# A change to a kernel

A Trainium2 kernel in Tile. Each change is traced through the code before it is run; then its result is given, and at the end why.

## The inputs

From the reference program:

~~~python
D_MODEL = 1024
BATCH = 1
SEQ = 512
DEPTH = 2
N_A_LAYERS = DEPTH // 2
N_B_LAYERS = DEPTH - N_A_LAYERS
EPS = 1e-6
NEG_INF = -1e30
GDN_QK_HEADS = 8
GDN_V_HEADS = 16
GDN_HEAD_DIM = 128
GDN_QK_DIM = GDN_QK_HEADS * GDN_HEAD_DIM
GDN_V_DIM = GDN_V_HEADS * GDN_HEAD_DIM
GDN_CONV_DIM = 2 * GDN_QK_DIM + GDN_V_DIM
GDN_IN_DIM = GDN_CONV_DIM + GDN_V_DIM + 2 * GDN_V_HEADS
GDN_CONV_WIDTH = 4
GDN_CHUNK = 64
SWA_Q_HEADS = 16
SWA_KV_HEADS = 4
SWA_GROUP = SWA_Q_HEADS // SWA_KV_HEADS
SWA_HEAD_DIM = 64
SWA_WINDOW = 128
SWA_BLOCK = 128
REL_BUCKETS = 32
REL_MAX_DISTANCE = 128
D_FF = 2816
FFN_CONV_WIDTH = 3
kernel_name = 'hybrid_gdn_swa_yoco'
_drawn_inputs = setup_inputs
def setup_inputs(seed: int = 0) -> dict:
    key = jax.random.key(seed)
    ks = jax.random.split(key, 24)
    f32 = jnp.float32
    def nrm(k, shape, scale):
        return jax.random.normal(k, shape, f32) * scale
    def gain(k, shape):
        return 1.0 + 0.02 * jax.random.normal(k, shape, f32)
    dt = jnp.exp(jax.random.uniform(ks[5], (N_A_LAYERS, GDN_V_HEADS), f32,
                                    minval=math.log(1e-3), maxval=math.log(1e-1)))
    return {
        'x': nrm(ks[0], (BATCH, SEQ, D_MODEL), 1.0),
        'a_norm_w': gain(ks[1], (N_A_LAYERS, D_MODEL)),
        'a_w_in': nrm(ks[2], (N_A_LAYERS, D_MODEL, GDN_IN_DIM), D_MODEL ** -0.5),
        'a_conv_w': nrm(ks[3], (N_A_LAYERS, GDN_CONV_WIDTH, GDN_CONV_DIM), GDN_CONV_WIDTH ** -0.5),
        'a_a_log': jnp.log(jax.random.uniform(ks[4], (N_A_LAYERS, GDN_V_HEADS), f32,
                                              minval=1.0, maxval=16.0)),
        'a_dt_bias': dt + jnp.log(-jnp.expm1(-dt)),
        'a_out_norm_w': gain(ks[6], (N_A_LAYERS, GDN_HEAD_DIM)),
        'a_w_out': nrm(ks[7], (N_A_LAYERS, GDN_V_DIM, D_MODEL), GDN_V_DIM ** -0.5),
        'kv_norm_w': gain(ks[8], (D_MODEL,)),
        'w_kv': nrm(ks[9], (D_MODEL, 2 * SWA_KV_HEADS * SWA_HEAD_DIM), D_MODEL ** -0.5),
        'b_norm_w': gain(ks[10], (N_B_LAYERS, D_MODEL)),
        'b_w_q': nrm(ks[11], (N_B_LAYERS, D_MODEL, SWA_Q_HEADS * SWA_HEAD_DIM), D_MODEL ** -0.5),
        'b_sinks': nrm(ks[12], (N_B_LAYERS, SWA_Q_HEADS), 0.5),
        'b_w_o': nrm(ks[13], (N_B_LAYERS, SWA_Q_HEADS * SWA_HEAD_DIM, D_MODEL),
                     (SWA_Q_HEADS * SWA_HEAD_DIM) ** -0.5),
        'rel_bias_table': nrm(ks[14], (REL_BUCKETS, SWA_Q_HEADS), 0.5),
        'ffn_norm_w': gain(ks[15], (DEPTH, D_MODEL)),
        'ffn_w_up': nrm(ks[16], (DEPTH, D_MODEL, 2 * D_FF), D_MODEL ** -0.5),
        'ffn_conv_w': nrm(ks[17], (DEPTH, FFN_CONV_WIDTH, 2 * D_FF), FFN_CONV_WIDTH ** -0.5),
        'ffn_conv_b': nrm(ks[18], (DEPTH, 2 * D_FF), 0.02),
        'ffn_w_down': nrm(ks[19], (DEPTH, D_FF, D_MODEL), D_FF ** -0.5),
        'final_norm_w': gain(ks[20], (D_MODEL,)),
    }
def setup_inputs(seed=0):
    import zlib
    import numpy as np
    out = dict(_drawn_inputs(seed))
    spreads = {}
    factors = {'a_out_norm_w': 4.357,
     'kv_norm_w': 8.0,
     'b_norm_w': 8.0,
     'b_sinks': 64.0,
     'ffn_norm_w': 2.879,
     'ffn_conv_b': 3.022,
     'final_norm_w': 8.722}
    for name, (base, spread) in spreads.items():
        noise = np.random.default_rng([zlib.crc32(name.encode()), seed]).standard_normal(out[name].shape)
        drawn = base * np.exp(spread * noise) if base else spread * noise
        out[name] = jnp.asarray(drawn.astype(out[name].dtype))
    for name, factor in factors.items():
        out[name] = (out[name] * factor).astype(out[name].dtype)
    return out
~~~

## The kernel

This version passes the check below. Parts that the changes do not touch are left out, as marked.

~~~python
from contextlib import ExitStack
import concourse.bass as bass
import concourse.tile as tile
from concourse import mybir
from concourse.masks import make_identity
from concourse._compat import with_exitstack
F32 = mybir.dt.float32
F32R = mybir.dt.float32r
BF16 = mybir.dt.bfloat16
AF = mybir.ActivationFunctionType
ALU = mybir.AluOpType
AX = mybir.AxisListType
PSUM = bass.MemoryType.PSUM
DRAM = bass.MemoryType.DRAM
P = 128
T = 512
NC = T // P
D = 1024
KD = D // P
EPS = 1e-6
NEG = -1e30
HQK = 8
# ... lines 23 to 28 stand in the diff
    tc: tile.TileContext,
    x,
    a_norm_w,
    a_w_in,
# ... lines 33 to 52 left out
):
    nc = tc.nc
    V, S, G, PE, SP = nc.vector, nc.scalar, nc.gpsimd, nc.tensor, nc.sync
    cp = ctx.enter_context(tc.tile_pool(name="const", bufs=1))
    dp = ctx.enter_context(tc.tile_pool(name="scratch", bufs=1, space=DRAM))
    cnt = [0]
    def nm(s):
        cnt[0] += 1
        return f"{s}_{cnt[0]}"
# ... lines 62 to 76 stand in the diff
        st = wpool.tile([P, 8, 256], F32, tag="stage", bufs=2, name=nm("stage"))
        SP.dma_start(
            st[:, :kt, :],
            w[r0 : r0 + kt * P, c0 : c0 + 256].rearrange("(k p) c -> p k c", p=P),
        )
        return st
    def cast(st, kt, half, m=P):
        hi = wpool.tile([P, 8, P], F32R, tag="whi", bufs=3, name=nm("whi"))
        lo = wpool.tile([P, 8, P], F32R, tag="wlo", bufs=3, name=nm("wlo"))
        src = st[:, :kt, half * P : half * P + m]
        S.copy(hi[:, :kt, :m], src)
        V.tensor_tensor(lo[:, :kt, :m], src, hi[:, :kt, :m].bitcast(F32), op=ALU.subtract)
        return hi, lo
# ... lines 90 to 98 stand in the diff
    def split_scaled(src, col, hi, lo):
        S.activation(hi[:], src, AF.Identity, scale=col)
# ... lines 101 to 107 stand in the diff
    make_identity(nc, ident[:])
    identr = const([P, P], F32R, s="identr")
    S.copy(identr[:], ident[:])
    ones = const([P, P], s="ones")
    V.memset(ones[:], 1.0)
    epsc = const([P, 1], s="eps")
    V.memset(epsc[:], EPS)
    onec = ones[:, 0:1]
# ... lines 116 to 122 stand in the diff
            SP.dma_start(st[r : r + k, :], ap)
            r += k
        ps = bank("g")
        PE.transpose(ps[:, :n], st[:n, :], ident[:n, :n])
        t = const([P, n], s=s)
        V.tensor_copy(t[:], ps[:, :n])
        return t
    norm_c = columns(
# ... lines 131 to 136 left out
        ],
        128,
        "normc",
    )
# ... lines 141 to 147 stand in the diff
        V.reciprocal(r[:], r[:])
        V.tensor_scalar(xs[c][:], xs[c][:], r[:, 0:1], None, op0=ALU.mult)
    xh, xl = [], []
    for k in range(KD):
# ... lines 152 to 158 stand in the diff
    win = a_w_in[0]
    QKV = 2 * HQK * P + HV * P
    gst = wpool.tile([P, 8, 256], F32, tag="stage", bufs=2, name=nm("gst"))
    G.memset(gst[:, :, 0:48], 0.0)
    c_b = QKV + HV * P
    SP.dma_start(gst[:, :, 0:16], win[:, c_b : c_b + 16].rearrange("(k p) c -> p k c", p=P))
    SP.dma_start(gst[:, :, 32:48], win[:, c_b + 16 : c_b + 32].rearrange("(k p) c -> p k c", p=P))
    gw = cast(gst, KD, 0, m=48)
    gps = bank("d")
    mm3(gps[:48, :], gw, KD, xh, xl, m=48)
    cw_c = columns([a_conv_w[0].rearrange("j (r c) -> (j r) c", c=P)], 128, "cwc")
    gp16 = const([48, 2], s="gp16")
    SP.dma_start(gp16[32:48, 0:1], a_a_log.rearrange("a h -> h a"))
    SP.dma_start(gp16[32:48, 1:2], a_dt_bias.rearrange("a h -> h a"))
# ... lines 173 to 187 stand in the diff
    for c in range(NC):
        cs = slice(c * P, (c + 1) * P)
        V.tensor_tensor_scan(R[32:48, cs], ones[32:48, 0:P], sp_r[32:48, cs], 0.0, op0=ALU.mult, op1=ALU.add)
    for c in range(NC):
        cs = slice(c * P, (c + 1) * P)
# ... lines 193 to 202 stand in the diff
    G.memset(sk[:], 0.0)
    G.affine_select(sk[:], sk[:], pattern=[[-1, 16]], compare_op=ALU.not_equal, fill=1.0, base=0, channel_multiplier=1)
# ... lines 205 to 227 stand in the diff
    beta_t, gc_t, gd_t = hc(gt[:, :, 0:16]), hc(gt[:, :, 32:48]), hc(gt[:, :, 64:80])
    ngc = const([P, 16, NC], s="ngc")
    V.tensor_scalar(ngc[:], gc_t, -1.0, None, op0=ALU.mult)
    egc = const([P, 16, NC], s="egc")
    S.activation(egc[:], gc_t, AF.Exp)
    negegc = const([P, 16, NC], s="negegc")
    V.tensor_scalar(negegc[:], egc[:], -1.0, None, op0=ALU.mult)
    egd = const([P, 16, NC], s="egd")
    S.activation(egd[:], gd_t, AF.Exp)
    gl16 = const([P, 16, NC], s="gl16")
# ... lines 238 to 251 stand in the diff
    nk = const([P, 8, NC], s="nk")
    rk2 = const([P, 8, NC], s="rk2")
    brk = const([P, 16, NC], s="brk")
    kap = const([P, 16, NC], s="kap")
# ... lines 256 to 287 stand in the diff
        V.tensor_scalar(
            sse[:, a, pr, :], pss[:, 0:8].rearrange("p (i c) -> p i c", i=2), EPS, None, op0=ALU.add
# ... lines 290 to 296 stand in the diff
        for i in range(2):
            hs = slice(4 * g + 2 * i, 4 * g + 2 * i + 2)
            V.tensor_tensor(
                brk[:, hs, :],
                beta_t[:, hs, :],
                rk2[:, 2 * g + i : 2 * g + i + 1, :].to_broadcast([P, 2, NC]),
                op=ALU.mult,
            )
            V.tensor_tensor(kap[:, hs, :], brk[:, hs, :], egd[:, hs, :], op=ALU.mult)
        nts, dts = [], []
        for i in range(2):
            kT = k2[i]
            pk = bank("g")
            for c in range(NC):
                cs = slice(c * P, (c + 1) * P)
                PE.matmul(pk[:, cs], kT[:, cs], kT[:, cs], start=True, stop=True)
            for j in range(2):
# ... lines 314 to 329 stand in the diff
                        nd[g, hh, :, b, :, :].rearrange("n s c -> s n c"),
# ... lines 331 to 387 stand in the diff
                tv,
                N[:, s, s + 1 : 32].unsqueeze(2).to_broadcast([64, n, m]),
                Tm[:, s : s + 1, 0:m].to_broadcast([64, n, m]),
                op=ALU.mult,
            )
            V.tensor_tensor(Tm[:, s + 1 : 32, 0:m], Tm[:, s + 1 : 32, 0:m], tv, op=ALU.subtract)
        SP.dma_start(td[g].rearrange("h n b s c -> (h n b) s c"), Tm[:])
        for b in range(4):
            bs = slice(32 * b, 32 * b + 32)
            SP.dma_start(
                Xg[bs, :, :].rearrange("p h (n j) -> p (h n) j", n=NC)[:, :, bs],
# ... lines 399 to 548 stand in the diff
        for j in range(2):
            V.scalar_tensor_tensor(
                fs[:, :, j, :],
                sse[:, 1, 2 * g : 2 * g + 2, :],
                P * EPS,
                fs[:, :, j, :],
                op0=ALU.mult,
                op1=ALU.add,
            )
        S.activation(f_c[:, hs, :], f_c[:, hs, :], AF.Sqrt)
        V.reciprocal(f_c[:, hs, :], f_c[:, hs, :])
    def z_group(g):
        for i in range(2):
            st = load_stage(win, 0, 8, QKV + 512 * g + 256 * i)
            for j in range(2):
                h = 4 * g + 2 * i + j
# ... lines 565 to 614 stand in the diff
        SP.dma_start(x3, x[0, :, m * P : (m + 1) * P].rearrange("(c p) e -> p c e", p=P))
# ... lines 616 to 624 stand in the diff
            m = 2 * m2 + j
            ps = bank("d")
# ... lines 627 to 638 stand in the diff
                V.tensor_tensor(acc[:], acc[:], sq[:], op=ALU.add)
        return acc
    def rstd_rows(h):
        acc = square_sum(h)
        ps = bank("g")
        PE.matmul(ps[:], ones[:], acc[:], start=True, stop=True)
        r = r2("rstd")
        S.activation(r[:], ps[:], AF.Sqrt, bias=epsc[:, 0:1], scale=1.0 / D)
        V.reciprocal(r[:], r[:])
        return r
    def normed(h, off):
# ... lines 650 to 656 stand in the diff
    def ffn(l, h, last=False):
        wup, wdn = ffn_w_up[l], ffn_w_down[l]
        uh, ul = normed(h, NFFN + 8 * l)
        rs = rstd_rows(h)
        def tap(j, t):
            i = j * 2 * NF + t
            return fcw[l][:, i : i + 1] if i < 128 else onw_c[:, 4 * l + i - 128 : 4 * l + i - 127]
        def up(w, t, tag):
# ... lines 665 to 668 left out
            acc = r2(tag)
            b = CB + 2 * NF * l + t
            S.activation(acc[:], u[:], AF.Identity, bias=norm_c[:, b : b + 1], scale=tap(2, t))
            for d in (1, 2):
                V.scalar_tensor_tensor(
                    acc[:, d:], u[:, : T - d], tap(2 - d, t), acc[:, d:], op0=ALU.mult, op1=ALU.add
                )
            return acc
        for t0, t1 in ((0, 12), (12, 22)):
            gh, gl = [], []
# ... lines 679 to 685 stand in the diff
                    b = up(cast(sv, 8, j), NF + t + j, "va")
                    V.tensor_tensor(b[:], a[:], b[:], op=ALU.mult)
                    split(b[:], gp[:, j, :], lp[:, j, :])
                    gh.append(gp[:, j, :])
                    gl.append(lp[:, j, :])
            ku = (t1 - t0) // 2
            for m2 in range(KD // 2):
                sts = [load_stage(wdn, (t0 + u * ku) * P, ku, 256 * m2) for u in range(2)]
                for j in range(2):
                    m = 2 * m2 + j
                    ps = bank("d")
# ... lines 697 to 703 stand in the diff
        wf = wpool.tile([P, D], F32, tag="whi", bufs=3, name=nm("wf"))
        SP.dma_start(wf[:], final_norm_w.rearrange("(a d) -> a d", a=1).to_broadcast([P, D]))
        acc = square_sum(h)
        ps = bank("g")
        for c in range(NC):
            PE.matmul(ps[:, c : c + 1], acc[:, c * P : (c + 1) * P], onec, start=True, stop=True)
# ... lines 710 to 712 left out
        for c in range(NC):
            for hf in range(2):
                pt = bank("d")
# ... lines 716 to 725 left out
    def bias_rows():
        SP.dma_start(sink[:], b_sinks[0:1, :].to_broadcast([P, 16]))
        V.tensor_scalar(nsink[:], sink[:], -1.0, None, op0=ALU.mult)
        oh_t = r2("u")
        SP.dma_start(oh_t[0:32, 0:P], onehot)
        SP.dma_start(oh_t[0:32, P : P + 16], rel_bias_table)
        rp = bank("d")
        PE.matmul(rp[0:16, 0:P], oh_t[0:32, P : P + 16], oh_t[0:32, 0:P], start=True, stop=True)
        rrow = r2("u")
# ... lines 735 to 746 stand in the diff
                G.memset(t[64:128, 0, :].bitcast(F32), 0.0)
        kxh, kxl = normed(h, NKV)
        rs = rstd_rows(h)
        for kv in range(2):
            st = load_stage(w_kv, 0, 8, 256 * kv)
            for i in range(2):
# ... lines 753 to 756 left out
                if kv == 0:
                    for j in range(2):
# ... lines 759 to 761 left out
                        hn_, hf_ = kbh[g][near, j, :], kbh[g][far, 1 - j, :]
                        S.copy(hn_, src)
                        S.copy(hf_, src)
                        V.tensor_tensor(kbl[g][near, j, :], src, hn_.bitcast(F32), op=ALU.subtract)
                        V.tensor_tensor(kbl[g][far, 1 - j, :], src, hn_.bitcast(F32), op=ALU.subtract)
                else:
# ... lines 768 to 779 stand in the diff
            if p % 2 == 0:
                stq[p // 2] = load_stage(b_w_q[0], 0, 8, 128 * p)
            bt = r2("u")
            b3 = bt[:].rearrange("p (j k) -> p j k", j=2)
            SP.dma_start(b3, toep[:, 2 * p : 2 * p + 2, 0:256])
            ps = bank("d")
# ... lines 786 to 788 left out
            qh, ql = r2("qh", F32R), r2("ql", F32R)
            split(qf[:], qh, ql)
            return qh, ql, b3
        def attend(p, qh, ql, b3):
            g = p // 2
            po = bank("p")
            for n in range(NC):
                ns = slice(n * P, (n + 1) * P)
                k0 = max(n - 1, 0) * P
                W = (n + 1) * P - k0
# ... lines 799 to 814 left out
                V.tensor_tensor(den, den, es, op=ALU.add)
                V.reciprocal(den, den)
                for j in range(2):
                    V.tensor_scalar(e3[:, j, :], e3[:, j, :], den[:, j : j + 1], None, op0=ALU.mult)
                pt = bank("g")
                nt = 2 * W // P
# ... lines 821 to 840 stand in the diff
        ah, al, at = [], [], []
        qs = [query(0), query(1)]
        for p in range(8):
            a, b = attend(p, *qs[p])
            ah.append(a)
            al.append(b)
            if p + 2 < 8:
                qs.append(query(p + 2))
        for m2 in range(KD // 2):
            st = load_stage(b_w_o[0], 0, 8, 256 * m2)
            for j in range(2):
# ... lines 852 to 861 stand in the diff
    "a_norm_w",
    "a_w_in",
    "a_conv_w",
# ... lines 865 to 884 left out
def kernel(**inputs):
# ... lines 886 to 896 left out
    for name in _INS + ["onehot"]:
        a = onehot if name == "onehot" else _np.ascontiguousarray(inputs[name])
        arrays[f"in_{name}_dram"] = a
        args.append(nc.dram_tensor(f"in_{name}_dram", a.shape, _mybir.dt.from_np(a.dtype), kind="ExternalInput").ap())
    for i, (shape, dtype) in enumerate(_OUTS):
        dt = _mybir.dt.from_np(_np.dtype(dtype))
        args.append(nc.dram_tensor(f"out_{i}_dram", shape, dt, kind="ExternalOutput").ap())
# ... lines 904 to 907 left out
~~~

## The check

Each version is built for the chip and then run in the instruction-level simulator with its race detector on. The run must end, and the outputs must be finite and agree with the reference within bounds. A version can fail by a data race, a semaphore race, a deadlock, NaN or inf, wrong values, a read of memory that it has not written, or a refusal by the build. The simulator fills memory that was never written with NaN and refuses most reads of bytes that still belong to an earlier tile. Tile gives a tile its slot at its first write; tiles of one tag take their slots in the order in which the code first writes them, while other ready work may be reordered; a deadlock over slots is found when the kernel is built.

## Change 1, to the kernel above

~~~diff
--- before.py
+++ after.py
@@ -23,6 +23,7 @@
 HV = 16
 DFF = 2816
 NF = DFF // P
+DBG = None
 @with_exitstack
 def kernel_body(
     ctx: ExitStack,
@@ -62,15 +63,31 @@
     wpool = ctx.enter_context(tc.tile_pool(name="weights", bufs=1, side="right"))
     psum = ctx.enter_context(tc.tile_pool(name="ps", bufs=1, space=PSUM))
     BANKS = {"d": 3, "g": 2, "s": 2, "p": 1}
-    scan_st, prep_st = ExitStack(), ExitStack()
-    cur = {
-        "scan": scan_st.enter_context(tc.tile_pool(name="scan", bufs=1, reuse_waits="tile")),
-        "rows": prep_st.enter_context(tc.tile_pool(name="prep", bufs=1, side="right", reuse_waits="tile")),
+    main = ctx.enter_context(tc.tile_pool(name="main", bufs=1))
+    PAIRS = {"sy": 4, "nt": 2, "kT": 2, "qT": 2, "at": 2, "ktok": 2, "vt": 2, "pz": 2, "m32": 1}
+    ROWS = {
+        "xh": 8,
+        "xl": 8,
+        "acc": 2,
+        "sz": 2,
+        "va": 2,
+        "dt": 4,
+        "ol": 1,
+        "zl": 1,
+        "rq": 2,
+        "S": 2,
+        "p6s": 1,
+        "gr": 1,
     }
-    def row(tag, bufs, dt=F32, n=T, pool="rows"):
-        return cur[pool].tile([P, n], dt, tag=tag, bufs=bufs, name=nm(tag))
+    def row(tag, dt=F32, n=T):
+        return main.tile([P, n], dt, tag=tag, bufs=ROWS[tag], name=nm(tag))
+    def pair(tag, dt=F32):
+        return main.tile([P, 2, T], dt, tag=tag, bufs=PAIRS[tag], name=nm(tag))
     def bank(tag):
         return psum.tile([P, T], F32, tag=tag, bufs=BANKS[tag], name=nm(tag))
+    def dbg(name, ap):
+        if DBG is not None and name in DBG:
+            SP.dma_start(DBG[name], ap)
     def const(shape, dt=F32, s="c"):
         return cp.tile(list(shape), dt, name=nm(s))
     def load_stage(w, r0, kt, c0):
@@ -90,9 +107,9 @@
     def mm3(ps, w, kt, xh, xl, first=True, last=True, m=P):
         hi, lo = w
         for k in range(kt):
-            PE.matmul(ps, hi[:, k, :m], xh[k][:], start=first and k == 0, stop=False)
+            PE.matmul(ps, hi[:, k, :m], xh[k], start=first and k == 0, stop=False)
             PE.matmul(ps, hi[:, k, :m], xl[k][:], start=False, stop=False)
-            PE.matmul(ps, lo[:, k, :m], xh[k][:], start=False, stop=last and k == kt - 1)
+            PE.matmul(ps, lo[:, k, :m], xh[k], start=False, stop=last and k == kt - 1)
     def split(src, hi, lo):
         S.copy(hi[:], src)
         V.tensor_tensor(lo[:], src, hi[:].bitcast(F32), op=ALU.subtract)
@@ -101,7 +118,7 @@
         V.scalar_tensor_tensor(lo[:], src, col, hi[:].bitcast(F32), op0=ALU.mult, op1=ALU.subtract)
     xs = []
     for c in range(NC):
-        xt = cur["scan"].tile([P, D], F32, tag="sy", bufs=4, name=nm("xt"))
+        xt = main.tile([P, D], F32, tag="sy", bufs=4, name=nm("xt"))
         SP.dma_start(xt[:], x[0, c * P : (c + 1) * P, :])
         xs.append(xt)
     ident = const([P, P], s="ident")
@@ -116,7 +133,7 @@
     warm = const([P, 1], s="warm")
     S.activation(warm[:], epsc[:], AF.Sqrt)
     def columns(parts, n, s):
-        st = row("acc", 2, n=P)
+        st = row("acc", n=P)
         r = 0
         for ap in parts:
             k = ap.shape[0]
@@ -141,7 +158,7 @@
     NA, NFFN, NKV, NB, CB = 0, 8, 24, 32, 40
     rx = []
     for c in range(NC):
-        junk = row("nt", 4, BF16, n=D, pool="scan")
+        junk = main.tile([P, D], F32, tag="nt", bufs=2, name=nm("junk"))
         r = const([P, 1], s="rx")
         S.activation(junk[:], xs[c], AF.Square, accum_out=r[:])
         S.activation(r[:], r[:], AF.Sqrt, bias=epsc[:, 0:1], scale=1.0 / D)
@@ -152,7 +169,7 @@
         ps = bank("g") if k % 2 else bank("s")
         for c in range(NC):
             PE.transpose(ps[:, c * P : (c + 1) * P], xs[c][:, k * P : (k + 1) * P], ident[:])
-        h, l = row("xh", 8, F32R), row("xl", 8, F32R)
+        h, l = row("xh", F32R), row("xl", F32R)
         split_scaled(ps[:], norm_c[:, NA + k : NA + k + 1], h, l)
         xh.append(h)
         xl.append(l)
@@ -173,15 +190,15 @@
     nega = const([48, 1], s="nega")
     S.activation(nega[32:48, :], gp16[32:48, 0:1], AF.Exp)
     V.tensor_scalar(nega[32:48, :], nega[32:48, :], -1.0, None, op0=ALU.mult)
-    R = row("sz", 2)
+    R = row("sz")
     G.memset(R[0:80, :], 0.0)
     dtb = gp16[32:48, 1:2]
-    sp_a = row("va", 2)
+    sp_a = row("va")
     S.activation(R[0:16, :], gps[0:16, :], AF.Sigmoid)
     S.activation(sp_a[32:48, :], gps[32:48, :], AF.Abs, bias=dtb)
     S.activation(sp_a[32:48, :], sp_a[32:48, :], AF.Exp, scale=-1.0)
     S.activation(sp_a[32:48, :], sp_a[32:48, :], AF.Ln, bias=ones[32:48, 0:1])
-    sp_r = row("va", 2)
+    sp_r = row("va")
     S.activation(sp_r[32:48, :], gps[32:48, :], AF.Relu, bias=dtb)
     V.tensor_tensor(sp_a[32:48, :], sp_a[32:48, :], sp_r[32:48, :], op=ALU.add)
     V.tensor_scalar(sp_r[32:48, :], sp_a[32:48, :], nega[32:48, 0:1], None, op0=ALU.mult)
@@ -193,10 +210,10 @@
         V.tensor_scalar(
             R[64:80, cs], R[32:48, cs], -1.0, R[32:48, c * P + P - 1 : c * P + P], op0=ALU.mult, op1=ALU.add
         )
-    gr = cur["scan"].tile([48, T], F32R, name="gr")
-    G.memset(gr[:].bitcast(F32), 0.0)
+    gr = row("gr", F32R)[0:48, :]
+    G.memset(gr.bitcast(F32), 0.0)
     S.copy(gr[0:16, :], R[32:48, :])
-    ghi2 = row("sz", 2, F32R)
+    ghi2 = row("sz", F32R)
     S.copy(ghi2[32:48, :], R[32:48, :])
     V.tensor_tensor(gr[32:48, :], R[32:48, :], ghi2[32:48, :].bitcast(F32), op=ALU.subtract)
     sk = const([48, 16], s="sk")
@@ -205,23 +222,23 @@
     G.affine_select(sk[:], sk[:], pattern=[[-1, 16]], compare_op=ALU.not_equal, fill=1.0, base=-32, channel_multiplier=1)
     skr = const([48, 16], F32R, s="skr")
     S.copy(skr[:], sk[:])
-    mneg = row("acc", 2)
+    mneg = row("acc", n=P)
     G.memset(mneg[:], 0.0)
     G.affine_select(
-        mneg[:].rearrange("p (c t) -> p c t", c=NC),
-        mneg[:].rearrange("p (c t) -> p c t", c=NC),
-        pattern=[[0, NC], [1, P]],
+        mneg[:],
+        mneg[:],
+        pattern=[[1, P]],
         compare_op=ALU.is_ge,
         fill=-(2.0**100),
         base=0,
         channel_multiplier=-1,
     )
-    mnegr = cur["scan"].tile([P, T], F32R, name="mnegr")
+    mnegr = const([P, P], F32R, s="mnegr")
     S.copy(mnegr[:], mneg[:])
     gtp = bank("g")
     for c in range(NC):
         PE.transpose(gtp[:, c * 80 : c * 80 + 80], R[0:80, c * P : (c + 1) * P], ident[0:80, 0:80])
-    gt = cur["scan"].tile([P, NC, 80], F32, name="gt")
+    gt = const([P, NC, 80], s="gt")
     S.copy(gt[:], gtp[:, 0 : NC * 80].rearrange("p (c r) -> p c r", c=NC))
     def hc(ap):
         return ap.rearrange("p c h -> p h c")
@@ -238,14 +255,12 @@
     V.tensor_tensor(gl16[:], gc_t, gd_t, op=ALU.add)
     egl = const([P, 16, NC], s="egl")
     S.activation(egl[:], gl16[:], AF.Exp)
-    def srow(tag, bufs, dt=F32, n=T):
-        return row(tag, bufs, dt, n, pool="scan")
-    Xg = cur["scan"].tile([P, 4, T], F32, name="Xg")
+    Xg = main.tile([P, 4, T], F32, tag="Xg", bufs=1, name="Xg")
     G.memset(Xg[:], 0.0)
-    m32 = cur["scan"].tile([P, T], F32, name="m32")
-    pz = cur["scan"].tile([P, T], F32, name="pz")
-    G.memset(m32[:], 0.0)
-    G.memset(pz[:], 0.0)
+    m32 = pair("m32")[:].rearrange("p h (n j) -> p (h n) j", n=NC)
+    pz = [pair("pz")[:].rearrange("p h (n j) -> p (h n) j", n=NC) for _ in range(2)]
+    for t in [m32] + pz:
+        G.memset(t, 0.0)
     sso = const([P, 16, NC], s="sso")
     f_c = const([P, 16, NC], s="fc")
     sse = const([P, 2, 8, NC], s="sse")
@@ -256,32 +271,33 @@
     nd = dp.tile([4, 4, NC, 4, 32, 32], F32, name="nd")
     td = dp.tile([4, 4, NC, 4, 32, 32], F32, name="td")
     od = dp.tile([8, P, NC, 256], F32, name="od")
+    zd = dp.tile([HV, P, T], F32, name="zd")
     yd = dp.tile([HV, P, T], F32, name="yd")
     fconv_rows = ffn_conv_w.rearrange("l j (r c) -> l (j r) c", c=P)
     onw_c = columns([fconv_rows[0, 128:132, :], fconv_rows[1, 128:132, :], a_out_norm_w], 9, "onwc")
     fcw = [columns([fconv_rows[l, 0:128, :]], 128, "fcw") for l in range(2)]
     def conv_silu(ps, t, o):
-        acc = row("acc", 2)
+        acc = row("acc")
         S.activation(acc[:], ps[:], AF.Identity, scale=cw_c[:, 96 + t : 97 + t])
         for d in range(1, 4):
             col = cw_c[:, 32 * (3 - d) + t : 32 * (3 - d) + t + 1]
             V.scalar_tensor_tensor(acc[:, d:], ps[:, : T - d], col, acc[:, d:], op0=ALU.mult, op1=ALU.add)
-        S.activation(o[:], acc[:], AF.Silu)
+        S.activation(o, acc[:], AF.Silu)
         return o
-    def proj_pair(c0, t0, alloc):
+    def proj_pair(c0, t0, out=None):
         st = load_stage(win, 0, 8, c0)
         res = []
         for i in range(2):
             w = cast(st, 8, i)
             ps = bank("d")
             mm3(ps[:], w, KD, xh, xl)
-            res.append(conv_silu(ps, t0 + i, alloc()))
+            res.append(conv_silu(ps, t0 + i, out[:, i, :] if out else row("va")[:]))
         return res
     def square_cols(lst, a, pr):
         pss = bank("g")
         for i, t in enumerate(lst):
-            sq = row("va", 2)
-            S.activation(sq[:], t[:], AF.Square)
+            sq = row("va")
+            S.activation(sq[:], t, AF.Square)
             for c in range(NC):
                 col = i * 4 + c
                 PE.matmul(pss[:, col : col + 1], sq[:, c * P : (c + 1) * P], onec, start=True, stop=True)
@@ -290,7 +306,7 @@
         )
     def prep_keys(g):
         pr = slice(2 * g, 2 * g + 2)
-        k2 = proj_pair(HQK * P + 256 * g, 8 + 2 * g, lambda: srow("kT", 4))
+        k2 = proj_pair(HQK * P + 256 * g, 8 + 2 * g, pair("kT"))
         square_cols(k2, 0, pr)
         V.reciprocal(rk2[:, pr, :], sse[:, 0, pr, :])
         S.activation(nk[:, pr, :], sse[:, 0, pr, :], AF.Sqrt)
@@ -314,16 +330,24 @@
                 hh = 2 * i + j
                 h = 4 * g + hh
                 ps = bank("g")
-                PE.matmul(ps[:], skr[:, h : h + 1].to_broadcast([48, P]), gr[:], start=True, stop=False)
-                PE.matmul(ps[:], identr[:], mnegr[:], start=False, stop=True)
-                dt = row("dt", 4)
+                PE.matmul(ps[:], skr[:, h : h + 1].to_broadcast([48, P]), gr, start=True, stop=False)
+                PE.matmul(
+                    ps[:].rearrange("p (c t) -> p c t", c=NC),
+                    identr[:],
+                    mnegr[:].unsqueeze(1).to_broadcast([P, NC, P]),
+                    start=False,
+                    stop=True,
+                )
+                dt = row("dt")
                 for c in range(NC):
                     cs = slice(c * P, (c + 1) * P)
                     S.activation(dt[:, cs], ps[:, cs], AF.Exp, bias=ngc[:, h, c : c + 1])
                 d3 = dt[:].rearrange("p (c t) -> p c t", c=NC)
                 V.tensor_tensor(d3, d3, brk[:, h, :].unsqueeze(2).to_broadcast([P, NC, P]), op=ALU.mult)
-                nt = srow("nt", 4)
-                V.tensor_tensor(nt[:], pk[:], dt[:], op=ALU.mult)
+                if j == 0:
+                    nts.append(pair("nt"))
+                nt = nts[i][:, j, :]
+                V.tensor_tensor(nt, pk[:], dt[:], op=ALU.mult)
                 for b in range(4):
                     bs = slice(32 * b, 32 * b + 32)
                     SP.dma_start(
@@ -331,57 +355,58 @@
                         nt[bs, :].rearrange("p (n c) -> p n c", n=NC)[:, :, bs],
                     )
                 dts.append(dt)
-                nts.append(nt)
         return k2, nts, dts
-    def prep_rest(g, k2, dts):
-        q2 = proj_pair(256 * g, 2 * g, lambda: srow("qT", 4))
+    def prep_queries(g):
+        q2 = proj_pair(256 * g, 2 * g, pair("qT"))
         square_cols(q2, 1, slice(2 * g, 2 * g + 2))
+        return q2
+    def prep_rest(g, k2, q2, dts):
         ktok, ats, vs = [], [], []
         for i in range(2):
             pq = bank("g")
             for c in range(NC):
                 cs = slice(c * P, (c + 1) * P)
                 PE.matmul(pq[:, cs], k2[i][:, cs], q2[i][:, cs], start=True, stop=True)
+            a2 = pair("at")
             for j in range(2):
-                at = srow("at", 5)
-                V.tensor_tensor(at[:], pq[:], dts[2 * i + j][:], op=ALU.mult)
-                ats.append(at)
+                V.tensor_tensor(a2[:, j, :], pq[:], dts[2 * i + j][:], op=ALU.mult)
+                ats.append(a2[:, j, :])
         for i in range(2):
             ps = bank("g")
             for c in range(NC):
                 cs = slice(c * P, (c + 1) * P)
                 PE.transpose(ps[:, cs], k2[i][:, cs], ident[:])
+            kt = pair("ktok")
             for j in range(2):
-                kt = srow("ktok", 5)
                 V.tensor_tensor(
-                    kt[:].rearrange("p (c t) -> p c t", c=NC),
+                    kt[:, j, :].rearrange("p (c t) -> p c t", c=NC),
                     ps[:].rearrange("p (c t) -> p c t", c=NC),
                     kap[:, 4 * g + 2 * i + j, :].unsqueeze(2).to_broadcast([P, NC, P]),
                     op=ALU.mult,
                 )
-                ktok.append(kt)
+                ktok.append(kt[:, j, :])
         for i in range(2):
-            v2 = proj_pair(2 * HQK * P + 512 * g + 256 * i, 16 + 4 * g + 2 * i, lambda: row("va", 2))
+            v2 = proj_pair(2 * HQK * P + 512 * g + 256 * i, 16 + 4 * g + 2 * i)
+            vt = pair("vt")
             for j in range(2):
                 ps = bank("g")
                 for c in range(NC):
                     cs = slice(c * P, (c + 1) * P)
                     PE.transpose(ps[:, cs], v2[j][:, cs], ident[:])
-                vt = srow("vt", 5)
                 for c in range(NC):
                     cs = slice(c * P, (c + 1) * P)
-                    S.activation(vt[:, cs], ps[:, cs], AF.Copy, scale=nk[:, 2 * g + i, c : c + 1])
-                vs.append(vt)
-        return q2, ktok, ats, vs
+                    S.activation(vt[:, j, cs], ps[:, cs], AF.Copy, scale=nk[:, 2 * g + i, c : c + 1])
+                vs.append(vt[:, j, :])
+        return ktok, ats, vs
     def solve(g, nts):
-        N = cur["scan"].tile([64, 32, 32], F32, tag="sy", bufs=4, name=nm("sN"))
-        Tm = cur["scan"].tile([64, 32, 32], F32, tag="sy", bufs=4, name=nm("sT"))
+        N = main.tile([64, 32, 32], F32, tag="sy", bufs=4, name=nm("sN"))
+        Tm = main.tile([64, 32, 32], F32, tag="sy", bufs=4, name=nm("sT"))
         SP.dma_start(N[:], nd[g].rearrange("h n b s c -> (h n b) s c"))
         tf = Tm[:].rearrange("p a b -> p (a b)")
         G.memset(tf, 0.0)
         G.memset(tf[:, 0:1024:33], 1.0)
         for s in range(31):
-            tmp = cur["scan"].tile([64, 256], F32, tag="stmp", bufs=1, name=nm("stmp"))
+            tmp = main.tile([64, 256], F32, tag="stmp", bufs=1, name=nm("stmp"))
             n, m = 31 - s, s + 1
             tv = tmp[:, : n * m].rearrange("p (a b) -> p a b", a=n)
             V.tensor_tensor(
@@ -399,150 +424,146 @@
                 td[g, :, :, b, :, :].rearrange("h n c j -> c (h n) j"),
             )
     def levels(g, nts):
-        yp = [cur["scan"].tile([P, 2, T], F32, tag="sy", bufs=4, name=nm("Y")) for _ in range(2)]
         ys = []
-        for h in range(4):
-            Y = yp[h // 2][:, h % 2, :]
-            V.transpose(Y, Xg[:, h, :])
-            y3 = Y.rearrange("p (n j) -> p n j", n=NC)
-            X3 = Xg[:, h, :].rearrange("p (n j) -> p n j", n=NC)
-            n3 = nts[h][:].rearrange("p (n j) -> p n j", n=NC)
-            m3 = m32[:].rearrange("p (n j) -> p n j", n=NC)
-            S.copy(m3[0:32, :, 32:64], n3[0:32, :, 32:64])
-            S.copy(m3[64:96, :, 96:128], n3[64:96, :, 96:128])
+        for pr in range(2):
+            Yt = pair("sy")
+            X = Xg[:, 2 * pr : 2 * pr + 2, :]
+            V.transpose(Yt[:].rearrange("p h t -> p (h t)"), X.rearrange("p h t -> p (h t)"))
+            y4 = Yt[:].rearrange("p h (n j) -> p (h n) j", n=NC)
+            x4 = X.rearrange("p h (n j) -> p (h n) j", n=NC)
+            n4 = nts[pr][:].rearrange("p h (n j) -> p (h n) j", n=NC)
+            m4, z4 = m32, pz[pr]
+            S.copy(m4[0:32, :, 32:64], n4[0:32, :, 32:64])
+            S.copy(m4[64:96, :, 96:128], n4[64:96, :, 96:128])
             pP = bank("s")
-            for c in range(NC):
+            for c in range(8):
                 PE.matmul(
                     pP[:, 64 * c : 64 * c + 64].rearrange("p (a b) -> p a b", a=2),
-                    m32[:, c * P : (c + 1) * P],
-                    X3[:, c, :].rearrange("p (a b) -> p a b", a=2)[:, :, 0:32],
+                    m4[:, c, :],
+                    x4[:, c, :].rearrange("p (a b) -> p a b", a=2)[:, :, 0:32],
                     start=True,
                     stop=True,
                 )
-            pv = pz[:].rearrange("p (a b) -> p a b", a=8)
-            S.copy(pv[:, :, 0:32], pP[:, 0:256].rearrange("p (a b) -> p a b", a=8))
+            S.copy(
+                z4.rearrange("p n (a b) -> p (n a) b", a=2)[:, :, 0:32],
+                pP[:].rearrange("p (a b) -> p a b", b=32),
+            )
             pX = bank("p")
-            for c in range(NC):
+            for c in range(8):
                 PE.matmul(
-                    pX[0:64, 32 * c : 32 * c + 32],
-                    y3[:, c, 0:64],
-                    pz[:, c * P : c * P + 32],
-                    start=True,
-                    stop=True,
+                    pX[0:64, 32 * c : 32 * c + 32], y4[:, c, 0:64], z4[:, c, 0:32], start=True, stop=True
                 )
             pY = bank("s")
-            for c in range(NC):
+            for c in range(8):
                 PE.matmul(
                     pY[:, 64 * c : 64 * c + 64].rearrange("p (a b) -> p a b", a=2),
-                    pz[:, c * P : (c + 1) * P],
-                    y3[:, c, :].rearrange("p (a b) -> p a b", a=2)[:, :, 32:64],
+                    z4[:, c, :],
+                    y4[:, c, :].rearrange("p (a b) -> p a b", a=2)[:, :, 32:64],
                     start=True,
                     stop=True,
                 )
             V.tensor_scalar(
-                X3[32:64, :, 0:32],
-                pX[32:64, 0:128].rearrange("p (n j) -> p n j", n=NC),
+                x4[32:64, :, 0:32],
+                pX[32:64, 0:256].rearrange("p (n j) -> p n j", n=8),
                 -1.0,
                 None,
                 op0=ALU.mult,
             )
-            ya = Y.rearrange("p (a b) -> p a b", a=8)[:, :, 32:64]
-            V.tensor_tensor(ya, ya, pY[:, 0:256].rearrange("p (a b) -> p a b", a=8), op=ALU.subtract)
+            ya = Yt[:].rearrange("p h (a b) -> p (h a) b", b=64)[:, :, 32:64]
+            V.tensor_tensor(ya, ya, pY[:].rearrange("p (a b) -> p a b", b=32), op=ALU.subtract)
             p6 = bank("p")
-            for c in range(NC):
+            for c in range(8):
                 PE.matmul(
-                    p6[64:128, 64 * c : 64 * c + 64], n3[0:64, c, 64:128], X3[0:64, c, 0:64], start=True, stop=True
+                    p6[64:128, 64 * c : 64 * c + 64], n4[0:64, c, 64:128], x4[0:64, c, 0:64], start=True, stop=True
                 )
-            p6s = srow("p6s", 1, n=256)
-            S.copy(p6s[64:128, :], p6[64:128, 0:256])
+            p6s = row("p6s")
+            S.copy(p6s[64:128, :], p6[64:128, :])
             p7 = bank("s")
-            for c in range(NC):
+            for c in range(8):
                 PE.matmul(
                     p7[0:64, 64 * c : 64 * c + 64],
                     p6s[64:128, 64 * c : 64 * c + 64],
-                    y3[64:128, c, 64:128],
+                    y4[64:128, c, 64:128],
                     start=True,
                     stop=True,
                 )
-            yb = y3[0:64, :, 64:128]
-            V.tensor_tensor(yb, yb, p7[0:64, 0:256].rearrange("p (n j) -> p n j", n=NC), op=ALU.subtract)
-            ys.append(Y)
+            yb = y4[0:64, :, 64:128]
+            V.tensor_tensor(yb, yb, p7[0:64, :].rearrange("p (n j) -> p n j", n=8), op=ALU.subtract)
+            ys += [Yt[:, 0, :], Yt[:, 1, :]]
         G.memset(Xg[32:64, :, :].rearrange("p h (n j) -> p (h n) j", n=NC)[:, :, 0:32], 0.0)
         return ys
     def scan(g, k2, q2, ktok, ats, vs, ys):
-        st = [None, None]
+        st = None
         for c in range(NC):
             cs = slice(c * P, (c + 1) * P)
+            sn = row("S") if c < NC - 1 else None
             for i in range(2):
                 p = 2 * g + i
                 h0 = 2 * p
-                ot = srow("o", 3, n=256)
-                rhs = []
+                si = slice(256 * i, 256 * i + 256)
+                ot = main.tile([P, 256], F32, tag="o", bufs=3, name=nm("o"))
                 if c > 0:
                     ks = bank("s")
-                    PE.matmul(ks[:, 0:256], k2[i][:, cs], st[i][:], start=True, stop=True)
-                    PE.matmul(ks[:, 256:512], q2[i][:, cs], st[i][:], start=True, stop=True)
-                    rr = srow("rr", 2, n=256)
-                    qe = srow("qe", 2, n=256)
+                    PE.matmul(ks[:, 0:256], k2[i][:, cs], st[:, si], start=True, stop=True)
+                    PE.matmul(ks[:, 256:512], q2[i][:, cs], st[:, si], start=True, stop=True)
+                    rq = row("rq")
                     for j in range(2):
-                        h = h0 + j
                         V.scalar_tensor_tensor(
-                            rr[:, j * P : (j + 1) * P],
+                            rq[:, j * P : (j + 1) * P],
                             ks[:, j * P : (j + 1) * P],
-                            negegc[:, h, c : c + 1],
+                            negegc[:, h0 + j, c : c + 1],
                             vs[2 * i + j][:, cs],
                             op0=ALU.mult,
                             op1=ALU.add,
                         )
-                        rhs.append(rr[:, j * P : (j + 1) * P])
-                    for j in range(2):
-                        h = h0 + j
+                    for j in range(2, 4):
                         S.activation(
-                            qe[:, j * P : (j + 1) * P],
-                            ks[:, 256 + j * P : 256 + (j + 1) * P],
+                            rq[:, j * P : (j + 1) * P],
+                            ks[:, j * P : (j + 1) * P],
                             AF.Copy,
-                            scale=egc[:, h, c : c + 1],
+                            scale=egc[:, h0 + j - 2, c : c + 1],
                         )
+                    rhs = [rq[:, 0:P], rq[:, P : 2 * P]]
                 else:
                     rhs = [vs[2 * i + j][:, cs] for j in range(2)]
                 pu = bank("s")
                 for j in range(2):
                     PE.matmul(pu[:, j * P : (j + 1) * P], ys[2 * i + j][:, cs], rhs[j], start=True, stop=True)
-                us = srow("us", 2, n=256)
+                us = main.tile([P, 256], F32, tag="us", bufs=2, name=nm("us"))
                 S.copy(us[:], pu[:, 0:256])
                 if c < NC - 1:
                     pS = bank("p")
                     for j in range(2):
                         js = slice(j * P, (j + 1) * P)
                         PE.matmul(pS[:, js], ktok[2 * i + j][:, cs], us[:, js], start=True, stop=True)
-                    sn = srow("S", 4, n=256)
                     if c == 0:
-                        V.tensor_copy(sn[:], pS[:, 0:256])
+                        V.tensor_copy(sn[:, si], pS[:, 0:256])
                     else:
                         for j in range(2):
+                            sj = slice(256 * i + j * P, 256 * i + (j + 1) * P)
                             V.scalar_tensor_tensor(
-                                sn[:, j * P : (j + 1) * P],
-                                st[i][:, j * P : (j + 1) * P],
+                                sn[:, sj],
+                                st[:, sj],
                                 egl[:, h0 + j, c : c + 1],
                                 pS[:, j * P : (j + 1) * P],
                                 op0=ALU.mult,
                                 op1=ALU.add,
                             )
-                    st[i] = sn
                 po = bank("s")
                 for j in range(2):
                     js = slice(j * P, (j + 1) * P)
                     PE.matmul(po[:, js], ats[2 * i + j][:, cs], us[:, js], start=True, stop=True)
                 if c > 0:
-                    V.tensor_tensor(ot[:], qe[:], po[:, 0:256], op=ALU.add)
+                    V.tensor_tensor(ot[:], rq[:, 256:512], po[:, 0:256], op=ALU.add)
                 else:
                     V.tensor_copy(ot[:], po[:, 0:256])
                 for j in range(2):
-                    jk = srow("jk", 1, n=P)
+                    jk = main.tile([P, P], F32, tag="jk", bufs=1, name=nm("jk"))
                     S.activation(
                         jk[:], ot[:, j * P : (j + 1) * P], AF.Square, accum_out=sso[:, h0 + j, c : c + 1]
                     )
                 SP.dma_start(od[p, :, c, :], ot[:])
+            st = sn
         hs = slice(4 * g, 4 * g + 4)
         fs = f_c[:, hs, :].rearrange("p (i j) c -> p i j c", i=2)
         V.tensor_scalar(f_c[:, hs, :], sso[:, hs, :], 1.0 / P, None, op0=ALU.mult)
@@ -565,50 +586,71 @@
                 w = cast(st, 8, j)
                 ps = bank("d")
                 mm3(ps[:], w, KD, xh, xl)
-                sz = row("sz", 2) if g < 3 else srow("nt", 4)
+                sz = row("sz")
                 S.activation(sz[:], ps[:], AF.Silu)
-                gated(h, sz, sz)
-                SP.dma_start(yd[h], sz[:])
-    def gated(h, sz, y):
-        ot = row("ol", 1)
-        o3 = ot[:].rearrange("p (c e) -> p c e", c=NC)
-        j = h % 2
-        SP.dma_start(o3, od[h // 2, :, :, j * P : (j + 1) * P])
-        for c in range(NC):
-            cs = slice(c * P, (c + 1) * P)
-            S.activation(ot[:, cs], ot[:, cs], AF.Copy, scale=f_c[:, h, c : c + 1])
-        pt = bank("g")
-        for c in range(NC):
-            PE.transpose(pt[:, c * P : (c + 1) * P], ot[:, c * P : (c + 1) * P], ident[:])
-        V.scalar_tensor_tensor(y[:], pt[:], onw_c[:, 8:9], sz[:], op0=ALU.mult, op1=ALU.mult)
+                SP.dma_start(zd[h], sz[:])
+    def gate_group(g):
+        for h in range(4 * g, 4 * g + 4):
+            ot, y = (row("ol"), row("zl")) if g < 3 else (row("dt"), row("va"))
+            o3 = ot[:].rearrange("p (c e) -> p c e", c=NC)
+            j = h % 2
+            SP.dma_start(o3, od[h // 2, :, :, j * P : (j + 1) * P])
+            SP.dma_start(y[:], zd[h])
+            for c in range(NC):
+                cs = slice(c * P, (c + 1) * P)
+                S.activation(ot[:, cs], ot[:, cs], AF.Copy, scale=f_c[:, h, c : c + 1])
+            pt = bank("g")
+            for c in range(NC):
+                PE.transpose(pt[:, c * P : (c + 1) * P], ot[:, c * P : (c + 1) * P], ident[:])
+            V.scalar_tensor_tensor(y[:], pt[:], onw_c[:, 8:9], y[:], op0=ALU.mult, op1=ALU.mult)
+            SP.dma_start(yd[h], y[:])
     for g in range(4):
         k2, nts, dts = prep_keys(g)
         solve(g, nts)
-        q2, ktok, ats, vs = prep_rest(g, k2, dts)
+        q2 = prep_queries(g)
+        if g > 0:
+            z_group(g - 1)
+        ktok, ats, vs = prep_rest(g, k2, q2, dts)
         ys = levels(g, nts)
-        if g > 1:
-            z_group(g - 2)
+        if g > 0:
+            gate_group(g - 1)
         scan(g, k2, q2, ktok, ats, vs, ys)
-    z_group(2)
     z_group(3)
-    prep_st.close()
-    scan_st.close()
-    cur["rows"] = ctx.enter_context(tc.tile_pool(name="rows", bufs=1, reuse_waits="tile"))
-    ROWS = {"xh": 8, "xl": 8, "hsq": 3, "rstd": 1, "u": 3, "ga": 4, "va": 2, "qh": 2, "ql": 2, "h": 8}
-    def r2(tag, dt=F32):
-        return row(tag, ROWS[tag], dt)
-    def pair(tag):
-        return cur["rows"].tile([P, 2, T], F32R, tag=tag, bufs=8, name=nm(tag))
+    gate_group(3)
+    ROLES = {
+        "xh": ["xh"],
+        "xl": ["xl"],
+        "hsq": ["acc"],
+        "sum": ["ol"],
+        "pT": ["acc", "acc", "ol"],
+        "u": ["sz", "sz", "zl"],
+        "ga": ["dt"],
+        "va": ["va"],
+        "rstd": ["p6s"],
+        "qh": ["rq"],
+        "ql": ["S"],
+    }
+    YROLE = ["kT", "qT", "nt", "nt", "sy", "sy", "kT", "qT", "sy", "sy", "at", "at", "ktok", "ktok", "vt", "vt"]
+    turn = {}
+    def nxt(role, tags):
+        turn[role] = turn.get(role, -1) + 1
+        return tags[turn[role] % len(tags)]
+    def r2(role, dt=F32):
+        return row(nxt(role, ROLES[role]), dt)
+    def wide(role):
+        return pair(nxt("wide", YROLE), F32R)
     yh, yl = [], []
     for h2 in range(HV // 2):
-        a, b = pair("G"), pair("L")
+        a, b = wide("G"), wide("L")
         for j in range(2):
             yr = r2("u")
             SP.dma_start(yr[:], yd[2 * h2 + j])
             split(yr[:], a[:, j, :], b[:, j, :])
             yh.append(a[:, j, :])
             yl.append(b[:, j, :])
-    hT = []
+    h4 = main.tile([P, 4, T], F32, tag="Xg", bufs=1, name="h4")
+    h22 = [pair("pz") for _ in range(2)]
+    hT = [h4[:, m, :] for m in range(4)] + [h22[m // 2][:, m % 2, :] for m in range(4)]
     for m in range(KD):
         xr = r2("hsq")
         x3 = xr[:].rearrange("p (c e) -> p c e", c=NC)
@@ -616,9 +658,7 @@
         pt = bank("g")
         for c in range(NC):
             PE.transpose(pt[:, c * P : (c + 1) * P], x3[:, c, :], ident[:])
-        t = r2("h")
-        S.copy(t[:], pt[:])
-        hT.append(t)
+        S.copy(hT[m], pt[:])
     for m2 in range(KD // 2):
         sts = [load_stage(a_w_out[0], 1024 * u, 8, 256 * m2) for u in range(2)]
         for j in range(2):
@@ -627,12 +667,13 @@
             for u in range(2):
                 w = cast(sts[u], 8, j)
                 mm3(ps[:], w, 8, yh[8 * u : 8 * u + 8], yl[8 * u : 8 * u + 8], first=u == 0, last=u == 1)
-            V.tensor_tensor(hT[m][:], hT[m][:], ps[:], op=ALU.add)
+            V.tensor_tensor(hT[m], hT[m], ps[:], op=ALU.add)
+    dbg("h1", hT[0])
     def square_sum(h):
         acc = None
         for k in range(KD):
-            sq = r2("hsq")
-            S.activation(sq[:], h[k][:], AF.Square)
+            sq = r2("sum" if acc is None else "hsq")
+            S.activation(sq[:], h[k], AF.Square)
             if acc is None:
                 acc = sq
             else:
@@ -650,7 +691,7 @@
         xh, xl = [], []
         for k in range(KD):
             a, b = r2("xh", F32R), r2("xl", F32R)
-            split_scaled(h[k][:], norm_c[:, off + k : off + k + 1], a, b)
+            split_scaled(h[k], norm_c[:, off + k : off + k + 1], a, b)
             xh.append(a)
             xl.append(b)
         return xh, xl
@@ -679,7 +720,7 @@
             for t in range(t0, t1, 2):
                 sg = load_stage(wup, 0, 8, t * P)
                 sv = load_stage(wup, 0, 8, DFF + t * P)
-                gp, lp = pair("G"), pair("L")
+                gp, lp = wide("G"), wide("L")
                 for j in range(2):
                     a = up(cast(sg, 8, j), t + j, "ga")
                     S.activation(a[:], a[:], AF.Silu)
@@ -697,7 +738,7 @@
                     for u in range(2):
                         us = slice(u * ku, u * ku + ku)
                         mm3(ps[:], cast(sts[u], ku, j), ku, gh[us], gl[us], first=u == 0, last=u == 1)
-                    V.tensor_tensor(h[m][:], h[m][:], ps[:], op=ALU.add)
+                    V.tensor_tensor(h[m], h[m], ps[:], op=ALU.add)
         if last:
             final(h)
     def final(h):
@@ -735,12 +776,11 @@
         V.memset(rrow[0:16, :], NEG)
         V.tensor_copy(rrow[0:16, 1 : P + 1], rp[0:16, 0:P])
         SP.dma_start(rb[:], rrow[0:16, :].unsqueeze(1).to_broadcast([16, P, T]))
-    Vp = cur["rows"].tile([P, NC, 576], F32, name="Vp")
-    G.memset(Vp[:], 0.0)
+    Vp = main.tile([P, NC, 256], F32, tag="m32", bufs=1, name="Vp")
     def attention(h):
         toep = rb[:].rearrange("h r w -> h (r w)")[:, 0 : P * (T - 1)].rearrange("h (q w) -> q h w", w=T - 1)
-        kbh = [pair("G") for g in range(4)]
-        kbl = [pair("L") for g in range(4)]
+        kbh = [wide("G") for g in range(4)]
+        kbl = [wide("L") for g in range(4)]
         for a, b in zip(kbh, kbl):
             for t in (a, b):
                 G.memset(t[0:64, 1, :].bitcast(F32), 0.0)
@@ -768,12 +808,7 @@
                     pt = bank("g")
                     for c in range(NC):
                         PE.transpose(pt[:, c * P : (c + 1) * P], f[:, c * P : (c + 1) * P], ident[:])
-                    for j in range(2):
-                        c0 = 64 + P * (2 * i + j)
-                        S.copy(
-                            Vp[:, :, c0 : c0 + 64],
-                            pt[:].rearrange("p (c e) -> p c e", c=NC)[:, :, 64 * j : 64 * j + 64],
-                        )
+                    S.copy(Vp[:, :, i * P : (i + 1) * P], pt[:].rearrange("p (c e) -> p c e", c=NC))
         qxh, qxl = normed(h, NB)
         stq = {}
         def query(p):
@@ -821,20 +856,19 @@
                 for b in range(nt):
                     bs = slice(b * P, (b + 1) * P)
                     PE.transpose(pt[:, bs], e[:, bs], ident[:])
-                pT = r2("hsq")
+                pT = r2("pT")
                 S.copy(pT[:, 0 : 2 * W], pt[:, 0 : 2 * W])
                 for b in range(nt):
                     j, kb = b // (nt // 2), b % (nt // 2)
-                    c0 = P * g + (64 if j == 0 else 0)
                     PE.matmul(
-                        po[:, ns],
-                        Vp[:, k0 // P + kb, c0 : c0 + P],
+                        po[64 * j : 64 * j + 64, ns],
+                        Vp[:, k0 // P + kb, 64 * g : 64 * g + 64],
                         pT[:, b * P : (b + 1) * P],
-                        start=b == 0,
-                        stop=b == nt - 1,
+                        start=kb == 0,
+                        stop=kb == nt // 2 - 1,
                     )
             if p % 2 == 0:
-                at[:] = [pair("G"), pair("L")]
+                at[:] = [wide("G"), wide("L")]
             a, b = at[0][:, p % 2, :], at[1][:, p % 2, :]
             split(po[:], a, b)
             return a, b
@@ -852,10 +886,12 @@
                 m = 2 * m2 + j
                 ps = bank("d")
                 mm3(ps[:], cast(st, 8, j), KD, ah, al)
-                V.tensor_tensor(h[m][:], h[m][:], ps[:], op=ALU.add)
+                V.tensor_tensor(h[m], h[m], ps[:], op=ALU.add)
     bias_rows()
     ffn(0, hT)
+    dbg("h2", hT[0])
     attention(hT)
+    dbg("h3", hT[0])
     ffn(1, hT, last=True)
 _INS = [
     "x",
~~~

### Trace

1. Hunks in order.
 - `DBG = None`, `dbg()`: no-op helper.
 - Pools `scan`, `prep`, `rows` become one pool `main`, with `PAIRS` (4 KiB tiles) and `ROWS` (2 KiB tiles).
 - `mm3` passes `xh[k]` without `[:]`. `xt`, `junk`, `xh`, `R`, `sp_a`, `gr`, `ghi2` move tags.
 - `mneg`/`mnegr` shrink to [P, P]; the mask matmul broadcasts them. `gt` becomes a const.
 - `Xg`, `m32`, `pz[2]` move; new DRAM tile `zd`.
 - k, q, nt, at, ktok, vt become pairs; `levels` handles two heads per pass; `scan` uses joint `S` and `rq`.
 - `z_group` stores to `zd`; new `gate_group` reads it; the group loop is reordered.
 - `ROLES`/`YROLE` rotate tags in the second half; `hT` lies in tags `Xg` and `pz`.
 - `Vp` becomes [P, NC, 256]; the PV matmul writes 64-partition halves of `po`.

2. Space. Pairs: 4+2·7+1 = 19, times 4096 = 77824. `Xg` 8192. Rows: 8+8+2+2+2+4+1+1+2+2+1+1 = 34, times 2048 = 69632. `stmp` 1024, `o` 3072, `us` 2048, `jk` 512. `main` is 162304 bytes. Weights: stage 16384, `whi` 12288, `wlo` 12288, so 40960. Sum 203264.
 Const: ident, identr, ones, mnegr 2048; normc and cwc 1024; fcw 1024; gt 1280; ten [16, NC] tiles 2560; nk, rk2, sse 512; sk, skr, sink, nsink 256; onwc about 64; small columns at 32 bytes each about 256; rt and the six `sm` tiles 224. That is about 9248, total 212512. The Trainium skill's SBUF page gives 224 − 16 ≈ 208 KiB, or 212992. A few hundred bytes remain. The allocation of `sink` is not printed, so the margin is thin but positive on what shows.

3. Operand forms. `xh` holds tiles in the first half and in `normed`, and `PE.matmul(ps, hi[:, k, :m], xh[k], ...)` receives a bare tile. Does an instruction take one? `S.activation(junk[:], xs[c], ...)` of the checked version already passes a bare tile, though to another builder. That supports it without proving it for matmul. In the other calls `yh`, `gh`, `ah` are slices. `out[:, i, :] if out` needs a tile to be truthy; an ordinary object is.

4. Mask matmul. The first matmul writes 512 columns with `start=True`; the second sees the output as [P, 4, 128] and the moving operand as `mnegr` with a zero step over c. The old `pattern=[[0, NC], [1, P]]` gave the same 128 columns four times, so values agree. `gr` is 48 rows of its own tag, zeroed before partial writes; rows 16:32 stay zero.

5. Slots in the group loop. `sy` has 4: four `xt` first, released by the transposes. Group 0: N, Tm, Y0, Y1. Group 1: N and Tm take the two solve slots while Y of group 0 feeds the scan; Y of group 1 reuses the freed pair. `nt` has 2: `junk` four times, then two per group, freed by `levels(g)`, which precedes `prep_keys(g+1)`. `dt` has 4, all consumed in `prep_rest(g)`.
 Could `at` with 2 slots block? `prep_rest(1)` waits for `scan(0)` while holding a "g" bank. `scan(0)` uses banks "s" and "p" and tags `S`, `rq`, `o`, `us`, `jk`; none is held by `prep_rest(1)`. No cycle. The same holds for `ktok` and `vt`. `va`: two squares, then two v rows, released by transposes before the next pair.

6. `levels`. `y4`, `x4`, `n4` are [P, 8, 128], c running over (h, n). For c = 0 and c = 7, `pP` columns 0:64 and 448:512: exactly one bank. `z4.rearrange("p n (a b) -> p (n a) b", a=2)[:, :, 0:32]` is [P, 16, 32], matching `pP` with b=32. The other halves stay zero from `G.memset`. `pX` uses 256 columns and the read names 256 with n=8. `p6s[64:128, :]` is written in full before `p7` reads it. `V.transpose` covers 1024 columns of independent 32×32 blocks, the block operation the vector page describes, so two heads in a row behave as two calls. The final memset clears rows 32:64, columns 0:32 of all eight blocks per pair.

7. `scan`. c=0: `sn` is written for i=0 at 0:256 and i=1 at 256:512, `st = sn`. c=1: a second `S` tile; `st[:, si]` reads written halves; `sj` = 256i + 128j matches. c=3: `sn = None`, and no state is written under `c < NC - 1`. Live `S` tiles are at most 2, as allowed. In `rq`, columns 256:512 come from `ks[:, j*P...]` with j = 2, 3 and `egc[:, h0 + j - 2, ...]`: the q half with the right heads.

8. Gate order. `z_group(g-1)` writes `zd[h]`; `gate_group(g-1)` loads it and `od` after `scan(g-1)` set `f_c`. Group 3 is handled after the loop. Each `zd[h]` is a tracked DRAM tile region. `y` is overwritten in place elementwise, then stored to `yd[h]`.

9. `YROLE` rotation. One cycle holds kT 2, qT 2, nt 2, sy 4, at 2, ktok 2, vt 2 = 16, each tag at its capacity. Any 16 consecutive allocations fit. The `yd` phase takes 16. `ffn` takes 12 then 10; the first 12 die at the first down projection. Attention takes 8 for keys and 8 for `at`: 16 in all. This closes.

10. Other roles. Could the split of `u` into sz, sz, zl block where a pool of three did not? It would, if a long-lived `bt` sat in `zl` while short `u` tiles cycled. `bt` is one per query: if the turn starts at `sz`, query 0 sz, 1 sz, 2 zl after attend 0, 3 sz after attend 1. In order, this fits. The allocation of `e` and `qf` is left out, so it cannot be settled whether they use `u`. `pT` cycles acc, acc, ol and dies quickly. The running sum in `ol` never competes with the two `acc` squares; `rstd` in `p6s` is one, the count it had.

11. `hT` and `Vp`. `h4` takes the `Xg` slot after `levels(3)`; `h22` takes both `pz` slots, two rows each: 4+4 rows. `Vp` takes `m32`, [P, 4, 256] = 4 KiB. It loses its zeroing; is every column written? i = 0, 1 write columns 0:128 and 128:256 for all c. Yes.

12. PV. Old padding put V in rows 0:64 for j=0 and 64:128 for j=1; now `po[64 * j : 64 * j + 64, ns]` does it directly with M=64. `start=kb == 0` for j=1 clears bits over quadrants 2 and 3 only, by the Trainium skill's PSUM page (bank × written quadrants), so j=0 sums are safe; within one j the accumulation is contiguous. Clearing bits of earlier n columns leaves their data. Start partitions 0 and 64 are legal column positions on the tensor page. For n=0, nt=2: both halves start and stop at once. `split(po[:], a, b)` reads all 128 rows, all written.

13. Forecast. No step reaches a failure. The riskiest new access is the half-bank PV accumulation, closed by `start=kb == 0` on disjoint quadrants. Remaining doubts are the SBUF margin of a few hundred bytes, the bare tile in matmul, and the unseen tag of `e`. The forecast is a pass.

Verdict before the run: it passes the check (chance of passing: 77 in 100).

### Result

The version passed the check.

## Why change 1 passed

A near version deadlocked:

~~~text
DeadlockException: Deadlock detected!
Tile ol_1092_5328 (needed by I-5329, InstActivation from kernel.py::674) is waiting for a slot of tag 'ol' of pool 'main' (bufs=1); all of that tag's slots are held by ol_1089_5320.
Tile acc_1096_5340 (needed by I-5341, InstActivation from kernel.py::674) is waiting for a slot of tag 'acc' of pool 'main' (bufs=2); all of that tag's slots are held by acc_1093_5331, acc_1094_5334.
Tile d_1120_5468 (needed by I-5469, InstMatmult from kernel.py::110) is waiting for a slot of tag 'd' of pool 'ps' (bufs=3); all of that tag's slots are held by d_1105_5358, d_1110_5394, d_1115_5432.
[cut]
~~~

From that version to this one:

~~~diff
--- before.py
+++ after.py
@@ -621,5 +621,7 @@
         "xh": ["xh"],
         "xl": ["xl"],
-        "hsq": ["acc", "acc", "ol"],
+        "hsq": ["acc"],
+        "sum": ["ol"],
+        "pT": ["acc", "acc", "ol"],
         "u": ["sz", "sz", "zl"],
         "ga": ["dt"],
@@ -671,5 +673,5 @@
         acc = None
         for k in range(KD):
-            sq = r2("hsq")
+            sq = r2("sum" if acc is None else "hsq")
             S.activation(sq[:], h[k], AF.Square)
             if acc is None:
@@ -855,5 +857,5 @@
                     bs = slice(b * P, (b + 1) * P)
                     PE.transpose(pt[:, bs], e[:, bs], ident[:])
-                pT = r2("hsq")
+                pT = r2("pT")
                 S.copy(pT[:, 0 : 2 * W], pt[:, 0 : 2 * W])
                 for b in range(nt):
~~~

The likeliest break is the running sum in `square_sum`: its first tile lives through all eight squares, so no later square may need that tile's slot. `sq = r2("sum" if acc is None else "hsq")` keeps it in `ol`, while the other seven squares use the two `acc` slots, each freed by its add.

The near version drew the `hT` loads, all eight squares and `pT` from one role, `["acc", "acc", "ol"]`. Loading `hT` takes eight turns, 0 to 7, so the first `square_sum` starts at turn 8, and 8 % 3 = 2: the sum lands in `ol`, which has one slot. Squares k = 1 and 2 take `acc`; k = 3 needs `ol`. The message matches: `ol_1092_5328` waits for `ol_1089_5320`, three names later. `acc_1093_5331` and `acc_1094_5334` likely wait for adds behind the k = 3 add, so `acc_1096_5340`, k = 7, waits too. The `d` wait is likely downstream.

`pT` gets its own role, so attention no longer shares a turn counter with the squares. The rule comes from the code and the message: a tile held across a rotation must not share its only slot with that rotation when its last use waits for the later tiles, as the running sum's adds do. The build found this, so the near version was never simulated.

On a chip. No chip run of this version is shown, and a pass in the simulator leaves that open.

The trace in hindsight. Step 10 decided it: "The running sum in `ol` never competes with the two `acc` squares" holds. In the traced version the squares do not rotate over `ol`; the start 8 % 3 = 2 matters only with the near version's list.

Step 1 is false: "move tags". `xt`, `junk`, `xh`, `R`, `sp_a` and `ghi2` keep `sy`, `nt`, `xh`, `sz`, `va` and `sz`; they change pool, and only `gr` gains an explicit tag.

Step 10's "query 0 sz" rests on left-out lines. The printed takers before the queries, `yr` 16 times, `oh_t` and `rrow`, make 18 turns, and 18 % 3 = 0 would give `sz`, but any takers of `u` in the left-out lines would shift that start.

The pass settles the space margin (step 2's few hundred bytes, with the `sink` allocation unseen), the bare tile in `PE.matmul`, and the unseen tag of `e`, for build and simulator.

To carry over. When tiles are drawn from a rotating list of tags, compute the turn at which a long-lived accumulator is drawn, and check that no later draw within its life needs the same slot.
